# Moving the decode-stream differential-attention outputs (`o8`) out of the `attn` region into the idle halves of `gain` and `scaled`, with their stores to `mix_d`

A Trainium2 kernel in raw Bass, reviewed for correctness before it was run.

## The reference

~~~python
import math
import jax, jax.numpy as jnp
from jax import lax
import numpy as np
D_MODEL = 1024
BATCH = 1
SEQ = 1024
DEPTH = 1
DEC_BATCH = 8
DEC_SEQ = 16
PAST_LEN = 512
CHUNK = 64
HEAD_DIM = 64
A_HEADS = 8
A_KV_HEADS = 2
A_GROUP = A_HEADS // A_KV_HEADS
WINDOW = 128
WINDOW_CHUNKS = WINDOW // CHUNK
B_HEADS = 4
B_VDIM = 2 * HEAD_DIM
N_MEM = 256
X_HEADS = 4
X_HEAD_DIM = D_MODEL // X_HEADS
D_FF = 4 * D_MODEL
ROPE_THETA = 10000.0
EPS = 1e-6
Q_BLOCK = 128
A_Q = A_HEADS * HEAD_DIM
A_KV = A_KV_HEADS * HEAD_DIM
B_QK = B_HEADS * 2 * HEAD_DIM
B_V = B_HEADS * B_VDIM
D_IN = A_Q + 2 * A_KV + 2 * B_QK + B_V
D_MIX = A_Q + B_V
kernel_name = "hybrid_swa_sink_diffattn_stream_step"
def rmsnorm(x, g):
    xf = x.astype(jnp.float32)
    y = xf * lax.rsqrt(jnp.mean(xf * xf, axis=-1, keepdims=True) + EPS) * g.astype(jnp.float32)
    return y.astype(x.dtype)
def rope(x, pos):
    d = x.shape[-1]
    half = d // 2
    inv = ROPE_THETA ** (-jnp.arange(half, dtype=jnp.float32) * 2.0 / d)
    ang = pos.astype(jnp.float32)[:, None] * inv[None, :]
    shape = (ang.shape[0],) + (1,) * (x.ndim - 3) + (half,)
    cos = jnp.cos(ang).reshape(shape)
    sin = jnp.sin(ang).reshape(shape)
    xf = x.astype(jnp.float32)
    x1, x2 = xf[..., :half], xf[..., half:]
    return jnp.concatenate([x1 * cos - x2 * sin, x2 * cos + x1 * sin], axis=-1).astype(x.dtype)
def project(xn, w_in, pos):
    b, s = xn.shape[:2]
    p = xn @ w_in
    cuts = [A_Q, A_Q + A_KV, A_Q + 2 * A_KV, A_Q + 2 * A_KV + B_QK, A_Q + 2 * A_KV + 2 * B_QK]
    qa, ka, va, qb, kb, vb = jnp.split(p, cuts, axis=-1)
    qa = rope(qa.reshape(b, s, A_HEADS, HEAD_DIM), pos)
    ka = rope(ka.reshape(b, s, A_KV_HEADS, HEAD_DIM), pos)
    va = va.reshape(b, s, A_KV_HEADS, HEAD_DIM)
    qb = rope(qb.reshape(b, s, B_HEADS, 2, HEAD_DIM), pos)
    kb = rope(kb.reshape(b, s, B_HEADS, 2, HEAD_DIM), pos)
    vb = vb.reshape(b, s, B_HEADS, B_VDIM)
    return qa, ka, va, qb, kb, vb
def swa_core(q, k, v, mask, sink):
    s = jnp.einsum('bnqkgd,bnskd->bnkgqs', q, k).astype(jnp.float32) * (HEAD_DIM ** -0.5)
    s = jnp.where(mask[None, :, None, None], s, -jnp.inf)
    sk = sink.astype(jnp.float32)[None, None, :, :, None, None]
    m = jnp.maximum(jnp.max(s, axis=-1, keepdims=True), sk)
    p = jnp.exp(s - m)
    denom = jnp.sum(p, axis=-1, keepdims=True) + jnp.exp(sk - m)
    w = (p / denom).astype(v.dtype)
    return jnp.einsum('bnkgqs,bnskd->bnqkgd', w, v)
def swa_prompt(qa, ka, va, sink):
    b, s = qa.shape[:2]
    nc = s // CHUNK
    qc = qa.reshape(b, nc, CHUNK, A_KV_HEADS, A_GROUP, HEAD_DIM)
    padw = ((0, 0), (WINDOW_CHUNKS, 0), (0, 0), (0, 0), (0, 0))
    kp = jnp.pad(ka.reshape(b, nc, CHUNK, A_KV_HEADS, HEAD_DIM), padw)
    vp = jnp.pad(va.reshape(b, nc, CHUNK, A_KV_HEADS, HEAD_DIM), padw)
    kband = jnp.concatenate([kp[:, j:j + nc] for j in range(WINDOW_CHUNKS + 1)], axis=2)
    vband = jnp.concatenate([vp[:, j:j + nc] for j in range(WINDOW_CHUNKS + 1)], axis=2)
    jchunk = jnp.arange((WINDOW_CHUNKS + 1) * CHUNK) // CHUNK
    valid = (jnp.arange(nc)[:, None] - WINDOW_CHUNKS + jchunk[None, :]) >= 0
    mask = jnp.broadcast_to(valid[:, None, :], (nc, CHUNK, valid.shape[1]))
    o = swa_core(qc, kband, vband, mask, sink.reshape(A_KV_HEADS, A_GROUP))
    return o.reshape(b, s, A_Q)
def swa_sample(qa, ka, va, ck, cv, sink):
    b, q = qa.shape[:2]
    k_all = jnp.concatenate([ck, ka], axis=1)
    v_all = jnp.concatenate([cv, va], axis=1)
    mask = jnp.ones((1, q, k_all.shape[1]), dtype=bool)
    o = swa_core(qa.reshape(b, 1, q, A_KV_HEADS, A_GROUP, HEAD_DIM), k_all[:, None], v_all[:, None],
                 mask, sink.reshape(A_KV_HEADS, A_GROUP))
    return o.reshape(b, q, A_Q), k_all[:, -WINDOW:], v_all[:, -WINDOW:]
def diff_core(q, k, v, mask, lam):
    s = jnp.einsum('bqhcd,bkhcd->bhcqk', q, k).astype(jnp.float32) * (HEAD_DIM ** -0.5)
    s = jnp.where(mask, s, -jnp.inf)
    p = jax.nn.softmax(s, axis=-1)
    a = p[:, :, 0] - lam * p[:, :, 1]
    return jnp.einsum('bhqk,bkhe->bqhe', a.astype(v.dtype), v)
def diff_prompt(qb, kb, vb, lam):
    b, s = qb.shape[:2]
    nqb = s // Q_BLOCK
    qblk = jnp.moveaxis(qb.reshape(b, nqb, Q_BLOCK, B_HEADS, 2, HEAD_DIM), 1, 0)
    kchunk = jnp.arange(s) // CHUNK
    def blk(args):
        i, qi = args
        qchunk = (i * Q_BLOCK + jnp.arange(Q_BLOCK)) // CHUNK
        mask = kchunk[None, :] <= qchunk[:, None]
        return diff_core(qi, kb, vb, mask, lam)
    o = lax.map(blk, (jnp.arange(nqb), qblk))
    return jnp.moveaxis(o, 0, 1).reshape(b, s, B_HEADS, B_VDIM)
def diff_sample(qb, kb, vb, ck, cv, lam):
    k_all = jnp.concatenate([ck, kb], axis=1)
    v_all = jnp.concatenate([cv, vb], axis=1)
    mask = jnp.ones((qb.shape[1], k_all.shape[1]), dtype=bool)
    return diff_core(qb, k_all, v_all, mask, lam)
def mem_kv(mem, g_mem, w_xkv):
    b, n = mem.shape[:2]
    kv = (rmsnorm(mem, g_mem) @ w_xkv).reshape(b, n, 2, X_HEADS, X_HEAD_DIM)
    return kv[:, :, 0], kv[:, :, 1]
def cross_attn(hn, mk, mv, w_xq, w_xo):
    b, s = hn.shape[:2]
    q = (hn @ w_xq).reshape(b, s, X_HEADS, X_HEAD_DIM)
    sc = jnp.einsum('bqhd,bkhd->bhqk', q, mk).astype(jnp.float32) * (X_HEAD_DIM ** -0.5)
    p = jax.nn.softmax(sc, axis=-1).astype(mv.dtype)
    o = jnp.einsum('bhqk,bkhd->bqhd', p, mv).reshape(b, s, D_MODEL)
    return o @ w_xo
def sq_relu_mlp(hn, w_up, w_down):
    return jnp.square(jax.nn.relu(hn @ w_up)) @ w_down
def setup_inputs(seed: int = 0) -> dict:
    key = jax.random.key(seed)
    ks = jax.random.split(key, 32)
    f32 = jnp.float32
    nrm = lambda k, shape, scale: jax.random.normal(k, shape, f32) * scale
    gain = lambda k, shape: 1.0 + 0.02 * jax.random.normal(k, shape, f32)
    return {
        "x_prompt": nrm(ks[0], (BATCH, SEQ, D_MODEL), 1.0),
        "x_sample": nrm(ks[1], (DEC_BATCH, DEC_SEQ, D_MODEL), 1.0),
        "cache_swa_k": nrm(ks[2], (DEPTH, DEC_BATCH, WINDOW, A_KV_HEADS, HEAD_DIM), 1.0),
        "cache_swa_v": nrm(ks[3], (DEPTH, DEC_BATCH, WINDOW, A_KV_HEADS, HEAD_DIM), 1.0),
        "cache_diff_k": nrm(ks[4], (DEPTH, DEC_BATCH, PAST_LEN, B_HEADS, 2, HEAD_DIM), 1.0),
        "cache_diff_v": nrm(ks[5], (DEPTH, DEC_BATCH, PAST_LEN, B_HEADS, B_VDIM), 1.0),
        "cache_mem_k": nrm(ks[6], (DEPTH, DEC_BATCH, N_MEM, X_HEADS, X_HEAD_DIM), 1.0),
        "cache_mem_v": nrm(ks[7], (DEPTH, DEC_BATCH, N_MEM, X_HEADS, X_HEAD_DIM), 1.0),
        "mem_prompt": nrm(ks[8], (BATCH, N_MEM, D_MODEL), 1.0),
        "g_attn": gain(ks[9], (DEPTH, D_MODEL)),
        "w_in": nrm(ks[10], (DEPTH, D_MODEL, D_IN), D_MODEL ** -0.5),
        "a_sinks": nrm(ks[11], (DEPTH, A_HEADS), 1.0),
        "lam_q1": nrm(ks[12], (DEPTH, HEAD_DIM), 0.1),
        "lam_k1": nrm(ks[13], (DEPTH, HEAD_DIM), 0.1),
        "lam_q2": nrm(ks[14], (DEPTH, HEAD_DIM), 0.1),
        "lam_k2": nrm(ks[15], (DEPTH, HEAD_DIM), 0.1),
        "g_subln": gain(ks[16], (DEPTH, B_VDIM)),
        "w_out": nrm(ks[17], (DEPTH, D_MIX, D_MODEL), D_MIX ** -0.5),
        "g_mem": gain(ks[18], (DEPTH, D_MODEL)),
        "w_xkv": nrm(ks[19], (DEPTH, D_MODEL, 2 * D_MODEL), D_MODEL ** -0.5),
        "g_cross": gain(ks[20], (DEPTH, D_MODEL)),
        "w_xq": nrm(ks[21], (DEPTH, D_MODEL, D_MODEL), D_MODEL ** -0.5),
        "w_xo": nrm(ks[22], (DEPTH, D_MODEL, D_MODEL), D_MODEL ** -0.5),
        "g_mlp": gain(ks[23], (DEPTH, D_MODEL)),
        "w_up": nrm(ks[24], (DEPTH, D_MODEL, D_FF), D_MODEL ** -0.5),
        "w_down": nrm(ks[25], (DEPTH, D_FF, D_MODEL), D_FF ** -0.5),
        "g_final": gain(ks[26], (D_MODEL,)),
    }
def reference(x_prompt, x_sample, cache_swa_k, cache_swa_v, cache_diff_k, cache_diff_v, cache_mem_k, cache_mem_v,
              mem_prompt, g_attn, w_in, a_sinks, lam_q1, lam_k1, lam_q2, lam_k2, g_subln, w_out, g_mem, w_xkv,
              g_cross, w_xq, w_xo, g_mlp, w_up, w_down, g_final):
    f32 = jnp.float32
    pos_p = jnp.arange(x_prompt.shape[1])
    pos_s = PAST_LEN + jnp.arange(x_sample.shape[1])
    hp, hs = x_prompt, x_sample
    p_swa_k, p_swa_v, p_diff_k, p_diff_v, p_mem_k, p_mem_v = [], [], [], [], [], []
    s_swa_k, s_swa_v, s_diff_k, s_diff_v = [], [], [], []
    for l in range(DEPTH):
        lam_init = 0.8 - 0.6 * math.exp(-0.3 * l)
        lam = (jnp.exp(jnp.sum(lam_q1[l].astype(f32) * lam_k1[l].astype(f32)))
               - jnp.exp(jnp.sum(lam_q2[l].astype(f32) * lam_k2[l].astype(f32))) + lam_init)
        qa, ka, va, qb, kb, vb = project(rmsnorm(hp, g_attn[l]), w_in[l], pos_p)
        oa = swa_prompt(qa, ka, va, a_sinks[l])
        ob = rmsnorm(diff_prompt(qb, kb, vb, lam), g_subln[l]) * (1.0 - lam_init)
        ob = ob.reshape(hp.shape[0], hp.shape[1], B_V)
        hp = hp + jnp.concatenate([oa, ob], axis=-1) @ w_out[l]
        mk, mv = mem_kv(mem_prompt, g_mem[l], w_xkv[l])
        hp = hp + cross_attn(rmsnorm(hp, g_cross[l]), mk, mv, w_xq[l], w_xo[l])
        hp = hp + sq_relu_mlp(rmsnorm(hp, g_mlp[l]), w_up[l], w_down[l])
        p_swa_k.append(ka[:, -WINDOW:]); p_swa_v.append(va[:, -WINDOW:])
        p_diff_k.append(kb); p_diff_v.append(vb)
        p_mem_k.append(mk); p_mem_v.append(mv)
        qa, ka, va, qb, kb, vb = project(rmsnorm(hs, g_attn[l]), w_in[l], pos_s)
        oa, nk, nv = swa_sample(qa, ka, va, cache_swa_k[l], cache_swa_v[l], a_sinks[l])
        ob = rmsnorm(diff_sample(qb, kb, vb, cache_diff_k[l], cache_diff_v[l], lam), g_subln[l]) * (1.0 - lam_init)
        ob = ob.reshape(hs.shape[0], hs.shape[1], B_V)
        hs = hs + jnp.concatenate([oa, ob], axis=-1) @ w_out[l]
        hs = hs + cross_attn(rmsnorm(hs, g_cross[l]), cache_mem_k[l], cache_mem_v[l], w_xq[l], w_xo[l])
        hs = hs + sq_relu_mlp(rmsnorm(hs, g_mlp[l]), w_up[l], w_down[l])
        s_swa_k.append(nk); s_swa_v.append(nv)
        s_diff_k.append(kb); s_diff_v.append(vb)
    y_prompt = rmsnorm(hp, g_final)
    y_sample = rmsnorm(hs, g_final)
    return (y_prompt, y_sample,
            jnp.stack(p_swa_k), jnp.stack(p_swa_v), jnp.stack(p_diff_k), jnp.stack(p_diff_v),
            jnp.stack(p_mem_k), jnp.stack(p_mem_v),
            jnp.stack(s_swa_k), jnp.stack(s_swa_v), jnp.stack(s_diff_k), jnp.stack(s_diff_v))
_drawn_inputs = setup_inputs
def setup_inputs(seed=0):
    import zlib
    import numpy as np
    out = dict(_drawn_inputs(seed))
    spreads = {}
    factors = {'g_attn': 2.848,
     'a_sinks': 8.0,
     'lam_q2': 8.0,
     'g_subln': 5.172,
     'g_mem': 2.902,
     'g_cross': 8.0,
     'g_mlp': 3.461,
     'g_final': 2.788}
    for name, (base, spread) in spreads.items():
        noise = np.random.default_rng([zlib.crc32(name.encode()), seed]).standard_normal(out[name].shape)
        drawn = base * np.exp(spread * noise) if base else spread * noise
        out[name] = __import__('jax').numpy.asarray(drawn.astype(out[name].dtype))
    for name, factor in factors.items():
        out[name] = (out[name] * factor).astype(out[name].dtype)
    return out
~~~

## The kernel before

This version read memory that it had not written, or went out of bounds:

~~~text
RuntimeError: Attempt to read data for sbuf tensor attn (id: 56) accessed memory that's potentially conflicting with
  - h (line 105, 
~~~

Parts that the change does not touch are left out, as marked.

~~~python
from contextlib import ExitStack
import concourse.bass as bass
from concourse import mybir
F32 = mybir.dt.float32
F32R = mybir.dt.float32r
ALU = mybir.AluOpType
ACT = mybir.ActivationFunctionType
AX = mybir.AxisListType
P = 128
D = 1024
KD = D // P
SEQ, DECB, DECS = 1024, 8, 16
PT = SEQ // P
TT = PT + 1
TOK = TT * P
HD = 64
EPS = 1e-6
NMEM = 256
MT = NMEM // P
UC = 256
UE = KD * UC
DFF = 4 * D
GF = 2
NG = DFF // (GF * P)
CH = 3 * P
NC3 = TOK // CH
NEG = -1e30
LAM_INIT = 0.2
PAST = 512
SWA = [("swa", t, kv) for t in range(PT) for kv in range(2)]
SWAS = [("swas", b, 0) for b in range(DECB)]
DIFF = [("diff", hd, t) for hd in range(4) for t in ([0, 1, *range(PT - 1, 1, -1)] if hd == 3 else range(PT))]
DIFFS = [("diffs", b, 0) for b in range(DECB)]
CROSS = [("cross", t, pair) for t in range(PT) for pair in range(2)]
CROSSS = [("crosss", pr, 0) for pr in range(DECB // 2)]
MIXED = [s for n, c in enumerate(CROSS) for s in ([c, CROSSS[n // 4]] if n % 4 == 1 else [c])]
_after = [s for s in DIFF if s[2] in (1, 3, 5)][:DECB]
MIXED_DIFF = [s for d in DIFF for s in ([d, DIFFS[_after.index(d)]] if d in _after else [d])]
STEPS = SWA + SWAS + MIXED_DIFF + MIXED
I_SWAS = len(SWA)
I_DIFF = I_SWAS + len(SWAS)
I_X = I_DIFF + len(MIXED_DIFF)
I_END = len(STEPS)
STEP_NO = {s: i for i, s in enumerate(STEPS)}
DIFF_NO = {STEP_NO[s]: n for n, s in enumerate(DIFF)}
I_LAST = STEP_NO[DIFFS[-1]]
HALVES = {"swa": 2, "swas": 1, "diff": 2, "diffs": 1, "cross": 1, "crosss": 1}
# ... lines 48 to 59 left out
H_AT = running(HALVES[s[0]] for s in STEPS)
G_AT = running(turn_groups(s) for s in STEPS)
PREP = {i: [] for i in range(-2, I_END)}
# ... lines 63 to 73 left out
for _g in range(4):
    for _b in range(1, DECB):
        PREP[STEP_NO[DIFFS[_b]] - 5 + _g].append((("kc_diff", 4 * _b + _g), 7))
    for _h in range(1, 4):
        PREP[STEP_NO[("diff", _h, 0)] - 5 + _g].append((("head", 4 * _h + _g), 7))
PREP[I_LAST + 5].append((("mix8", 0), 7))
for _m in range(DECB + 1):
    for _g in range(4):
        _i = -2 if _m < 3 else STEP_NO[CROSSS[(_m - 3) // 2]] + (4 * ((_m - 3) % 2) + _g) // 2
        PREP[_i].append((("k_x", 4 * _m + _g), 2 + _g % 2))
_ORDER = [-1, *range(I_X), -2, *range(I_X, I_END)]
PREP_LIST = [(i, what, bank) for i in _ORDER for what, bank in PREP[i]]
PREP_NO = {what: n for n, (_, what, _) in enumerate(PREP_LIST)}
def prep_before_on_bank(n):
    return max((m for m in range(n) if PREP_LIST[m][2] == PREP_LIST[n][2]), default=None)
def build(nc, a, o):
    ctx = ExitStack()
    with ctx:
        def dram(name, shape):
            return nc.dram_tensor(name, shape, F32).ap()
        def sb(name, shape, dt=F32):
            return ctx.enter_context(nc.sbuf_tensor(name, shape, dt))
        def region(*sets):
            out = []
            for n, tensors in enumerate(sets):
                guards = [nc.sbuf_tensor(*t) for t in tensors]
# ... lines 100 to 106 left out
        def sem(name):
            return ctx.enter_context(nc.semaphore(name))
        q_swa_d = dram("q_swa_d", [TOK, 512])
        q_diff_d = dram("q_diff_d", [TOK, 512])
        kv_swa_d = dram("kv_swa_d", [TOK, 256])
        mix_d = dram("mix_d", [TOK, D])
        qx_d = dram("qx_d", [D, TOK])
        h1_d = dram("h1_d", [TOK, D])
        (raw_parts,), (w_raw,) = region([("raw_parts", [P, 4, SEQ], F32R)], [("w_raw", [P, 2, UE], F32)])
        (w_idle,), (w_hi, w_lo) = region(
            [("w_idle", [P, 6, UE], F32)], [("w_hi", [P, 3, UE], F32R), ("w_lo", [P, 3, UE], F32R)])
        (scaled_part,), (scaled,) = region([("scaled_part", [P, SEQ], F32R)], [("scaled", [P, 2, D], F32)])
        gain = sb("gain", [P, D])
        ident = sb("ident", [P, P])
        sumsq = sb("sumsq", [P, 40])
        rstd = sb("rstd", [P, 40])
        mhalf = sb("mhalf", [P, DECB])
        pick = sb("pick", [P, 64])
        pick_c = sb("pick_c", [P, 2, 64])
# ... lines 126 to 135 left out
        neg_sink_row = sb("neg_sink_row", [P, 1])
        subln = sb("subln", [P, P])
        negmax = sb("negmax", [P, 4, 4])
        den = sb("den", [P, 4, 4])
# ... lines 140 to 144 left out
        orstd = sb("orstd", [P, 4, 4])
        osum8 = sb("osum8", [P, DECB])
        ovar8 = sb("ovar8", [P, DECB])
        orstd8 = sb("orstd8", [P, DECB])
        oscale = sb("oscale", [P, 4])
        junk = sb("junk", [P, P])
        (q_raw,), (ostage, heads_t), (qx_stage,), (p_x, pt_x, zx, oc), (sq, hid_hi, hid_lo) = region(
            [("q_raw", [P, TT, 512], F32)],
            [("ostage", [P, 4, 256], F32), ("heads_t", [P, 3, SEQ], F32R)],
            [("qx_stage", [P, 4, CH], F32)],
            [("p_x", [P, 2, 512], F32), ("pt_x", [P, 2, 512], F32), ("zx", [P, KD, DECB, 32], F32),
             ("oc", [P, 2, 256], F32)],
            [("sq", [P, 2, GF, CH], F32), ("hid_hi", [P, 2, GF, CH], F32R), ("hid_lo", [P, 2, GF, CH], F32R)])
        with nc.sbuf_tensor("attn", [P, 27 * D], F32) as attn:
            pass
        with nc.sbuf_tensor("attn_r", [P, 27 * D], F32R) as attn_r:
            pass
        (x_in, rope_tab, rope_a, rope_b, _, stage), (v_x, kt_x, v_x2), (h,) = region(
            [("x_in", [P, 4, D], F32), ("rope_tab", [P, TT * 96], F32), ("rope_a", [P, 2, UC], F32),
             ("rope_b", [P, 2, UC], F32), ("between", [P, 8064 - 5984], F32), ("stage", [P, 4, UC], F32)],
            [("v_x", [P, 2, MT, D], F32), ("kt_x", [P, 2, KD, NMEM], F32), ("v_x2", [P, D], F32)],
            [("h", [P, TT, D], F32)])
        (xt_hi, xt_lo), = region(
            [("xt_hi", [P, KD, TOK], F32R), ("xt_lo", [P, KD, TOK], F32R)])
        def part(offset, *shape):
            n = 1
            for x in shape:
                n *= x
            v = attn[:, offset:offset + n]
            if len(shape) == 2:
                return v.rearrange("p (a b) -> p a b", a=shape[0])
            if len(shape) == 3:
                return v.rearrange("p (a b c) -> p a b c", a=shape[0], b=shape[1])
            return v
        kv_all = part(0, TT, 256)
        qt_swa = part(2304, 4, TOK)
        kt_swa = part(6912, TOK)
        zd = part(2304, DECB, 4, 32)
        o8 = part(3328, DECB, P)
        kt8 = part(6400, 4, P)
        probs = part(8064, 2, 2048)
        turned = part(12160, 2, 1024)
        Y = 14208
        kc_diff = [part(Y + 2048 * p, 4, 512) for p in range(2)]
        ktc_diff = [part(Y + 4096 + 2048 * p, 4, 512) for p in range(2)]
        q8, k8 = part(Y + 6144, 512), part(Y + 6656, 512)
        vc_diff = [part(Y + 8192 + 2048 * p, 4, 512) for p in range(2)]
        vn_diff = [part(Y + 12288 + 512 * p, 512) for p in range(2)]
        zs = part(Y + 8192, DECB, P)
        kc_swa = part(Y + 9216, DECB, P)
        vc_swa = part(Y + 10240, DECB, P)
        ktc_swa = part(Y + 11264, DECB, P)
        vn_swa = part(Y + 12288, DECB, P)
        head_q, head_k = (w_idle[:, 1, SEQ * n:SEQ * (n + 1)].rearrange("p (t d) -> p t d", t=PT) for n in range(2))
        head_v = [w_idle[:, 4, SEQ * n:SEQ * (n + 1)].rearrange("p (t d) -> p t d", t=PT) for n in range(2)]
        q_head = [(heads_t[:, 0, :], heads_t[:, 1, :]), (raw_parts[:, 0, :], raw_parts[:, 1, :])]
        k_head = [(heads_t[:, 2, :], scaled_part[:, :]), (raw_parts[:, 2, :], raw_parts[:, 3, :])]
        k_head_lo = [attn_r[:, 0:SEQ], attn_r[:, 8064 - SEQ:8064]]
        mix8 = scaled[:, 1, :]
        mix_t = gain[:, :].rearrange("p (k t) -> p k t", k=KD)
        kraws = [w_raw[:, n, :].rearrange("p (t n) -> p t n", t=MT) for n in range(2)]
        free_hi, free_lo = w_idle[:, 0, :], w_idle[:, 3, :]
        def v_mem(m, kb):
            if m == 0:
                return v_x[:, 0, kb, :]
            return (v_x[:, 1, kb, :], free_hi[:, kb * D:(kb + 1) * D], (v_x2, gain)[kb][:, :])[(m - 1) % 3]
        def k_mem(m):
            if m == 0:
                return kt_x[:, 0]
            return (kt_x[:, 1], free_lo.rearrange("p (k n) -> p k n", k=KD))[(m - 1) % 2]
        def k_raw(m, kb):
            return v_mem(3, kb) if m == 0 else kraws[(m - 1) % 2][:, kb, :]
        def sem_of(sems, m):
            n = len(sems) - 1
            return (sems[n], 1) if m == 0 else (sems[(m - 1) % n], (m - 1) // n + 1)
        qx = [scaled[:, p, :].rearrange("p (k t) -> p k t", k=KD) for p in range(2)]
        banks = ctx.enter_context(nc.psum_tensor("banks", [P, 8 * 512], F32))
        ps = [banks[:, 512 * i:512 * i + 512] for i in range(8)]
# ... lines 223 to 285 left out
        s_mix8 = sem("s_mix8")
        s_mix8d = sem("s_mix8d")
        s_up = sem("s_up")
        s_relu = sem("s_relu")
# ... lines 290 to 298 left out
        U_KV, U_IN, U_OUT, U_XQ, U_XO, U_MLP = 0, 8, 17, 21, 25, 29
# ... lines 300 to 302 left out
        Q_KV, Q_IN, Q_OUT, Q_XQ, Q_XO = 0, 16, 97, 133, 157
        Q_END = Q_XO + 4 * TT
        F_MEM, F_N1, F_MIX, F_N2, F_N3, F_FIN = 0, 2, 11, 20, 29, 38
        IN_TILES = [*range(MT, TT), *range(MT)]
# ... lines 307 to 310 left out
        def wview(buf, u):
            return buf[:, wslot(u), :].rearrange("p (k n) -> p k n", k=KD)
        def last_step(u):
            if u < U_IN:
# ... lines 315 to 373 left out
        OSTORED = [*range(I_SWAS), *DIFF_NO]
# ... lines 375 to 419 left out
        def sample_columns(xt, pair):
            return xt[:, :, SEQ + 32 * pair:SEQ + 32 * pair + 32].rearrange("p (h b) t -> p b h t", b=2)
        def turned_back(i):
            return out_bank(i)[:, 0:256].rearrange("p (b h t) -> p b h t", b=2, h=4)
        PHASES = ((-1, 0, I_X), (-2, I_X, I_END))
        block = ctx.enter_context(nc.Block())
        @block.sync
        def _(sp):
            def load_unit(u):
                if u >= 2:
                    sp.wait_ge(s_wlo, u - 1)
                sp.dma_start(w_raw[:, u % 2, :].rearrange("p (k n) -> p k n", k=KD), units[u])\
                    .then_inc(s_raw[u % 2], 16)
            def load_tile(f, src):
# ... lines 434 to 436 left out
            def load_gain(name):
                g = a[name] if name == "g_final" else a[name][0]
                sp.dma_start(gain[:, :], g.partition_broadcast(P)).then_inc(s_gain, 16)
            def x_tile(t):
                return x_prompt[t * P:(t + 1) * P, :] if t < PT else x_sample
# ... lines 442 to 452 left out
            sp.dma_start(sink[:, :], a["a_sinks"][0].partition_broadcast(P)).then_inc(s_const, 16)
            sp.dma_start(sink_row[:, :], a["a_sinks"][0].unsqueeze(1).to_broadcast([8, DECS])).then_inc(s_const, 16)
            sp.dma_start(subln[:, :], a["g_subln"][0].partition_broadcast(P)).then_inc(s_const, 16)
            for t in range(2):
                load_tile(F_N1 + t, x_tile(IN_TILES[t]))
# ... lines 458 to 475 left out
            sp.dma_start(vc_swa, a["cache_swa_v"].rearrange("l b s h d -> s (l b) (h d)")).then_inc(s_swa_in, 16)
            sp.dma_start(vn_swa[0:DECS], kv_swa_d[SEQ:TOK, P:2 * P].rearrange("(b q) n -> q b n", q=DECS))\
                .then_inc(s_swa_in, 16)
            def load_stream_keys(b):
# ... lines 480 to 483 left out
            def load_stream_values(b):
                sp.wait_ge(s_av, I_DIFF if b < 2 else STEP_NO[DIFFS[b - 2]] + 1)
                sp.dma_start(vc_diff[b % 2], a["cache_diff_v"][0, b].rearrange("(t p) h d -> p t (h d)", p=P))\
                    .then_inc(s_vd[b % 2], 16)
                sp.dma_start(vn_diff[b % 2][0:DECS], dv_s[b * DECS:(b + 1) * DECS, :]).then_inc(s_vd[b % 2], 16)
            def load_head_queries_keys(hd):
                if hd >= 1:
                    sp.wait_ge(s_prep, PREP_NO[("head", 4 * hd - 1)] + 1)
                cs = slice(hd * P, (hd + 1) * P)
                for dst, src in ((head_q, q_diff_d[0:SEQ, cs]), (head_k, dk_p[:, cs])):
                    sp.dma_start(dst, src.rearrange("(t p) n -> p t n", p=P)).then_inc(s_head_in[hd % 2], 16)
            def load_head_values(hd):
                if hd >= 2:
# ... lines 497 to 502 left out
            load_stream_keys(0)
            sp.dma_start(q8, q_diff_d[SEQ:TOK, :]).then_inc(s_q8, 16)
            sp.dma_start(k8, dk_s).then_inc(s_q8, 16)
            load_head_values(0)
# ... lines 507 to 521 left out
            load_stream_values(5)
            load_stream_keys(7)
            load_stream_values(6)
            load_stream_values(7)
            load_head_queries_keys(3)
            load_head_values(3)
            sp.wait_ge(s_out, I_LAST + 1)
            sp.wait_ge(s_av, STEP_NO[("diff", 2, PT - 1)] + 1)
            for t in range(PT - 2):
                sp.dma_start(h[:, t, :], x_tile(t)).then_inc(s_h, 16)
            def load_mix(t):
                f = F_MIX + t
                if t < PT:
                    i = STEP_NO[("diff", 3, t)]
                    sp.wait_ge(s_ostore[slot_of(i)], 16 * (ostore_no[i] // 4 + 1))
                if t >= 2:
                    sp.wait_ge(s_tr, 2 * (f - 1))
                sp.dma_start(scaled[:, f % 2, :], mix_d[t * P:(t + 1) * P, :]).then_inc(s_mix[f % 2], 16)
            sp.wait_ge(s_mix8d, 16 * 5)
            load_gain("g_cross")
            load_mix(0)
            load_mix(1)
            sp.wait_ge(s_av, I_X)
            sp.wait_ge(s_out, I_X)
            for t in range(PT - 2, TT):
                sp.dma_start(h[:, t, :], x_tile(t)).then_inc(s_h_late, 16)
            for t in range(2, TT):
                load_mix(t)
                if t in (3, 5):
                    load_unit(U_OUT + 2 + (t - 3) // 2)
            load_unit(U_XQ)
            load_unit(U_XQ + 1)
            sp.wait_ge(s_evac, Q_XQ)
            sp.dma_start(h1_d.rearrange("(t p) n -> p t n", p=P), h[:, :, :]).then_inc(s_h1, 16)
            def load_memory_keys(m):
                if m >= 3:
                    sp.wait_ge(s_prep, PREP_NO[("k_x", 4 * (m - 2) + 3)] + 1)
# ... lines 559 to 597 left out
            load_memory_values(3)
            for p in range(1, DECB // 2):
                load_queries(2 * p)
                load_memory_values(2 * p + 2)
# ... lines 602 to 619 left out
            def load_up(g):
                sp.wait_ge(s_wlo, g * 2 + (U_MLP - 1))
                sp.dma_start(w_raw[:, 1, :].rearrange("p (k n) -> p k n", k=KD),
                             up_rows[:, :, bass.ds(g * UC, UC)]).then_inc(s_raw[1], 16)
            def load_down(g):
# ... lines 625 to 634 left out
            for t in range(TT):
                sp.wait_ge(s_y, t + 1)
                dst = y_prompt[t * P:(t + 1) * P, :] if t < PT else y_sample
                sp.dma_start(dst, h[:, t, :]).then_inc(s_yd[t % 2], 16)
            sp.wait_ge(s_yd[0], 16 * 5)
            sp.wait_ge(s_yd[1], 16 * 4)
        @block.gpsimd
        def _(pool):
            pool.memset(mhalf[:, :], -0.5).then_inc(s_mhalf, 1)
            pool.wait_ge(s_mhalf, 1)
            for dst, src in ((sk_s, "cache_swa_k"), (sv_s, "cache_swa_v")):
                old = a[src].rearrange("l b s h d -> (l b) s (h d)")
                pool.dma_start(dst[:, 0:P - DECS, :], old[:, DECS:P, :]).then_inc(s_cache, 16)
            def rsqrt(f):
                n = norm_no(f)
# ... lines 650 to 653 left out
            def store(q):
                pool.wait_ge(s_evac, q + 1)
                src = stage if q < Q_XQ else qx_stage
                for dst, part in stores(q):
                    staged = src[:, q % 4, part]
                    if len(dst.shape) == 3 and dst.shape[0] == P:
                        staged = staged.rearrange("p (g d) -> p g d", d=HD)
                    pool.dma_start(dst, staged).then_inc(s_store[q % 4], 16)
            for f in range(MT):
                rsqrt(f)
# ... lines 664 to 681 left out
            def store_heads(i):
                kind, x, y = STEPS[i]
                pool.wait_ge(s_out, i + 1)
                if kind == "swa":
                    dst = mix_d[x * P:(x + 1) * P, y * 256:(y + 1) * 256]
                else:
                    dst = mix_d[y * P:(y + 1) * P, 512 + x * P:512 + (x + 1) * P]
                k = slot_of(i)
                pool.dma_start(dst, ostage[:, k, 0:dst.shape[1]]).then_inc(s_ostore[k], 16)
            for i in range(I_X + 3):
                if i == I_SWAS + 1:
                    pool.wait_ge(s_sc, H_AT[I_SWAS])
                    pool.memset(zd, 0.0).then_inc(s_zero, 1)
                if i == I_LAST + 9:
                    pool.wait_ge(s_mix8q, 1)
                    pool.tensor_scalar(ovar8[:, :], osum8[:, :], 1.0 / P, EPS, ALU.mult, ALU.add).then_inc(s_mix8v, 1)
                    pool.wait_ge(s_mix8v, 1)
                    pool.tensor_tensor(orstd8[:, :], ovar8[:, :], mhalf[:, :], ALU.pow).then_inc(s_mix8r, 1)
                if i == I_LAST + 12:
                    pool.wait_ge(s_prepev, PREP_NO[("mix8", 0)] + 1)
                    pool.dma_start(mix_d[SEQ:TOK, 0:512], mix8[:, 0:512]).then_inc(s_mix8d, 16)
                    pool.wait_ge(s_mix8, 1)
                    for hd in range(4):
                        pool.dma_start(mix_d[SEQ:TOK, 512 + hd * P:512 + (hd + 1) * P].rearrange("(b q) d -> q b d", q=DECS),
                                       o8[32 * hd:32 * hd + DECS, :, :]).then_inc(s_mix8d, 16)
                if i >= 3 and STEPS[i - 3][0] == "diff":
                    head_scale(i - 3)
                if i >= 3 and i - 3 in ostore_no:
                    store_heads(i - 3)
            for t in range(TT):
                rsqrt(F_N2 + t)
            for q in range(Q_XQ, Q_XO):
                store(q)
            for t in range(TT):
                rsqrt(F_N3 + t)
            for t in range(TT):
                rsqrt(F_FIN + t)
            pool.wait_ge(s_cache, 32)
            for i in range(4):
                pool.wait_ge(s_store[i], store_count[i])
        @block.scalar
        def _(act):
            def copy(out, in_, **kw):
# ... lines 725 to 730 left out
            def square(f):
# ... lines 732 to 736 left out
                if f >= F_FIN + 2:
                    act.wait_ge(s_sq, n - 1)
                nc.scalar.activation(scaled[:, f % 2, :], feed_source(f), ACT.Square,
                                     accum_out=sumsq[:, n:n + 1]).then_inc(s_sq, 1)
            def turned_hi(f, tok):
                for j in range(2):
# ... lines 743 to 766 left out
            def prep_out(n):
# ... lines 768 to 773 left out
                elif what == "q_swa":
                    act.wait_ge(s_zero, 1)
                    for hd in range(8):
                        rows = slice(64 * (hd // 4), 64 * (hd // 4) + 64)
                        last = copy(zs[rows, :, 16 * hd:16 * hd + 16],
                                    blocks[rows, hd % 4, :].rearrange("p (b q) -> p b q", q=DECS), scale=HD ** -0.5)
                elif what == "k_swa":
                    w = min(4, TT - 4 * k) * P
# ... lines 782 to 784 left out
                elif what == "head":
                    hd, g = divmod(k, 4)
                    for c in range(2):
                        rows = slice(64 * c, 64 * c + 64)
                        dst = (q_head if g < 2 else k_head)[hd % 2][c]
                        last = copy(dst[rows, 512 * (g % 2):512 * (g % 2) + 512], src[rows],
                                    scale=HD ** -0.5 if g < 2 else 1.0)
                    last.then_inc(s_headhi, 1)
                    return
                elif what == "q8":
                    act.wait_ge(s_zero, 2)
                    for hd in range(4):
                        for c in range(2):
                            rows = slice(64 * c, 64 * c + 64)
                            last = copy(zd[rows, :, hd, 16 * c:16 * c + 16],
                                        blocks[rows, hd, :].rearrange("p (b q) -> p b q", q=DECS), scale=HD ** -0.5)
                elif what == "k8":
                    last = copy(kt8, blocks)
                elif what == "mix8":
                    last = copy(mix8[:, 512 * k:512 * k + 512], src)
                elif what == "kc_diff":
                    b, kb = divmod(k, 4)
# ... lines 807 to 812 left out
            def turned_out(i):
                kind, x, y = STEPS[i]
                dst = turned[:, i % 2, :] if i < I_X else pt_x[:, i % 2, :]
                if i >= 2:
                    act.wait_ge(s_av, i - 1)
                for g in range(turn_groups(STEPS[i])):
# ... lines 819 to 821 left out
                    if kind == "swas":
                        copy(dst[:, 0:P], src[:, 0:P])
                        last = copy(dst[0:DECS, P:2 * P], src[0:DECS, P:2 * P])
                    elif kind == "diffs":
                        copy(dst[:, 0:256], src[:, 0:256])
                        last = copy(dst[0:DECS, 256:320], src[0:DECS, 256:320])
                    else:
                        w = 512
                        if kind == "diff":
                            w = min(4, y + 1 - 4 * g) * P
                        if kind == "crosss":
                            w = 256
                        last = copy(dst[:, 512 * g:512 * g + w], src[:, 0:w])
                    last.then_inc(s_at, 1)
            def exps(i, between):
# ... lines 837 to 842 left out
                for j in range(HALVES[kind]):
                    s, p = score_parts(i, j), prob_parts(i, j)
                    act.wait_ge(s_negmax, H_AT[i] + j + 1)
                    for g in range(s.shape[1]):
                        c = s.shape[1] * j + g
                        bias = negmax[:, i % 4, c:c + 1]
                        last = nc.scalar.activation(p[:, g, :], s[:, g, :], ACT.Exp, bias=bias,
                                                    accum_out=den[:, i % 4, c:c + 1])
                        if kind in ("swa", "swas"):
                            sk = sink[:, 4 * y + c:4 * y + c + 1] if kind == "swa" else sink_row[:, :]
# ... lines 853 to 856 left out
            def out_act(i):
                kind, x, y = STEPS[i]
                if kind == "diff":
                    act.wait_ge(s_av, i + 1)
                    nc.scalar.activation(junk[:, :], out_bank(i)[:, 0:P], ACT.Square, scale=rden[:, i % 4, 0:1],
                                         accum_out=osum[:, i % 4, 0:1]).then_inc(s_osq, 1)
                if kind == "cross":
                    act.wait_ge(s_av, i + 1)
                    copy(xt_hi[:, 4 * y:4 * y + 4, x * P:(x + 1) * P],
                         out_bank(i).rearrange("p (k t) -> p k t", k=4)).then_inc(s_ohi, 1)
                if kind == "crosss":
                    act.wait_ge(s_oct, x + 1)
                    copy(sample_columns(xt_hi, x), turned_back(i)).then_inc(s_ohi, 1)
            def attention(before, first, end):
                for what, _ in PREP[before]:
                    prep_out(PREP_NO[what])
                for i in range(first, end + 3):
                    if i == I_LAST + 8:
                        act.wait_ge(s_out, I_LAST + 1)
                        for b in range(DECB):
                            last = nc.scalar.activation(junk[:, :], o8[:, b, :], ACT.Square, accum_out=osum8[:, b:b + 1])
                        last.then_inc(s_mix8q, 1)
                    def outputs():
                        if first <= i - 2 < end and STEPS[i - 2][0] != "crosss":
                            out_act(i - 2)
                    if first <= i - 3 < end and STEPS[i - 3][0] == "crosss":
                        out_act(i - 3)
                    if first <= i - 2 < end:
                        turned_out(i - 2)
                    if i < end:
                        for what, _ in PREP[i][:1]:
                            prep_out(PREP_NO[what])
                        exps(i, outputs)
                        for what, _ in PREP[i][1:]:
                            prep_out(PREP_NO[what])
                    else:
                        outputs()
            attention(*PHASES[0])
            for t in range(TT):
# ... lines 896 to 926 left out
            def hidden_hi(ci, parity, free):
# ... lines 928 to 933 left out
                for b in range(GF):
                    act.wait_ge(s_relu, ci * 2 + (b + 1))
                    nc.scalar.activation(hid_hi[:, parity, b, :], sq[:, parity, b, :], ACT.Square).then_inc(s_hhi, 1)
            def final_square(t):
                act.wait_ge(s_hadd, NG * 18 - 18 + 2 * (t + 1))
# ... lines 939 to 962 left out
        def _(dve):
            V = nc.vector
# ... lines 965 to 973 left out
            def scale(f, gains):
                n = norm_no(f)
                dve.wait_ge(s_rstd, n + 1)
                dve.wait_ge(s_gain, 16 * gains)
                V.scalar_tensor_tensor(scaled[:, f % 2, :], feed_source(f), rstd[:, n:n + 1], gain[:, :],
                                       ALU.mult, ALU.mult).then_inc(s_xs, 1)
            def turned_lo(f, tok):
# ... lines 981 to 988 left out
            def finish_projection(q):
                bank = ps[q % 4]
                dve.wait_ge(s_gemm, q + 1)
                if q >= 4:
# ... lines 993 to 996 left out
                if not n:
                    V.tensor_copy(stage[:, q % 4, :], bank[:, 0:UC]).then_inc(s_evac, 1)
                    return
                hh = n // HD
# ... lines 1001 to 1008 left out
                if n < UC:
                    V.tensor_copy(stage[:, q % 4, n:UC], bank[:, n:UC]).then_inc(s_rope, 1)
                rope_steps[0] += 2 + (n < UC)
                dve.wait_ge(s_rope, rope_steps[0])
                V.tensor_tensor(stage[:, q % 4, 0:n], ra, rb, ALU.add).then_inc(s_evac, 1)
            def add_residual(q, first):
                c, t = divmod(q - first, TT)
                dst = h[:, t, c * UC:(c + 1) * UC]
                dve.wait_ge(s_gemm, q + 1)
                V.tensor_tensor(dst, dst, ps[q % 4][:, 0:UC], ALU.add).then_inc(s_evac, 1)
            def stage_cross_queries(q):
                dve.wait_ge(s_gemm, q + 1)
# ... lines 1021 to 1033 left out
            V.tensor_scalar(neg_sink_row[:, :], sink_row[:, :], -1.0, None, ALU.mult)
            V.tensor_scalar(subln[:, :], subln[:, :], 1.0 - LAM_INIT, None, ALU.mult)
            dve.wait_ge(s_lame, 1)
            row(V.scalar_tensor_tensor(neg_lam[:, :], lam_e[:, 1:2], LAM_INIT, lam_e[:, 0:1], ALU.subtract, ALU.subtract))
# ... lines 1038 to 1107 left out
            def out_dve(i):
                kind, x, y = STEPS[i]
                bank = out_bank(i)
                if kind in ("swa", "swas", "diffs"):
                    dve.wait_ge(s_av, i + 1)
                if i in ostore_no and ostore_no[i] >= 4:
                    dve.wait_ge(s_ostore[slot_of(i)], 16 * (ostore_no[i] // 4))
                if kind == "swa":
                    last = V.tensor_tensor(ostage[:, slot_of(i), :].rearrange("p (g d) -> p g d", g=4),
                                           bank.rearrange("p (g d) -> p g d", g=4),
                                           rden[:, i % 4, 0:4].unsqueeze(2).to_broadcast([P, 4, HD]), ALU.mult)
                elif kind == "diff":
                    dve.wait_ge(s_oscale, DIFF_NO[i] + 1)
                    last = V.scalar_tensor_tensor(ostage[:, slot_of(i), 0:P], bank[:, 0:P], oscale[:, i % 4:i % 4 + 1],
                                                  subln[:, :], ALU.mult, ALU.mult)
                elif kind == "swas":
                    for kv in range(2):
                        for par in range(2):
                            src = bank[64 * kv:64 * kv + 64, 0:P].rearrange("p (j r q) -> p j r q", r=2, q=DECS)
                            last = V.tensor_copy(
                                mix_t[64 * par:64 * par + 64, 2 * kv:2 * kv + 2, x * DECS:(x + 1) * DECS],
                                src[:, 2 * kv:2 * kv + 2, par, :])
                elif kind == "diffs":
                    last = V.tensor_copy(o8[:, x, :], bank[:, 0:P])
                else:
                    dve.wait_ge(s_ohi, i - I_X + 1)
                    if kind == "cross":
                        src = bank.rearrange("p (k t) -> p k t", k=4)
                        where = (slice(None), slice(4 * y, 4 * y + 4), slice(x * P, (x + 1) * P))
                        last = V.tensor_tensor(xt_lo[where], src, xt_hi[where].bitcast(F32), ALU.subtract)
                    else:
                        last = V.tensor_tensor(sample_columns(xt_lo, x), turned_back(i),
                                               sample_columns(xt_hi, x).bitcast(F32), ALU.subtract)
                last.then_inc(s_out, 1)
            def own_stream(i):
                x = STEPS[i][1]
                o, bank = oc[:, x % 2, :], out_bank(i)
                dve.wait_ge(s_av, i + 1)
                row(V.tensor_scalar(o, bank[:, 0:256], side[:, 0:1], None, ALU.mult))
                V.scalar_tensor_tensor(o, bank[:, 256:512], side[:, 1:2], o, ALU.mult, ALU.add).then_inc(s_oc, 1)
            def head_low(n):
                k = PREP_LIST[n][1][1]
# ... lines 1150 to 1152 left out
                dve.wait_ge(s_headhi, k + 1)
                for c in range(2):
                    rows, others = slice(64 * c, 64 * c + 64), slice(64 - 64 * c, 128 - 64 * c)
                    if g < 2:
                        q = q_head[hd % 2][c]
                        last = V.scalar_tensor_tensor(q[others, cs], src[rows], HD ** -0.5, q[rows, cs].bitcast(F32),
                                                      ALU.mult, ALU.subtract)
                    else:
                        kk = k_head[hd % 2][c]
                        V.tensor_copy(kk[others, cs], kk[rows, cs].bitcast(F32))
                        last = V.tensor_tensor(k_head_lo[hd % 2][rows, cs], src[rows], kk[rows, cs].bitcast(F32),
                                               ALU.subtract)
                last.then_inc(s_prepev, 1)
            def attention(before, first, end):
                for i in range(first, end + 3):
                    if i == I_LAST + 10:
                        dve.wait_ge(s_mix8r, 1)
                        for b in range(DECB):
                            last = V.scalar_tensor_tensor(o8[:, b, :], o8[:, b, :], orstd8[:, b:b + 1], subln[:, :],
                                                          ALU.mult, ALU.mult)
                        last.then_inc(s_mix8, 1)
                    if i == first == I_X:
                        row(V.memset(zx[:, :, :, :], 0.0))
                        dve.wait_ge(s_qx[0], 16)
                        src = qx[0].rearrange("p k (b r q) -> p k b r q", r=2, q=DECS)
                        for r in range(2):
                            V.tensor_copy(zx[:, :, r::2, 16 * r:16 * r + 16], src[:, :, :, r, :]).then_inc(s_zx, 1)
                    ahead = int(i < end and STEPS[i][0] == "diff")
                    if ahead:
                        row_max(i, [0])
                    if first <= i - 3 < end:
                        out_dve(i - 3)
                    if first <= i - 1 < end:
                        combine(i - 1)
                    if i < end:
                        row_max(i, range(ahead, HALVES[STEPS[i][0]]))
                        for what, _ in PREP[i]:
# ... lines 1190 to 1252 left out
            def final_scale(t):
                n = norm_no(F_FIN + t)
                dve.wait_ge(s_rstd, n + 1)
                dve.wait_ge(s_gain, 16 * 5)
                V.scalar_tensor_tensor(h[:, t, :], h[:, t, :], rstd[:, n:n + 1], gain[:, :],
                                       ALU.mult, ALU.mult).then_inc(s_y, 1)
            def add_down(ci, odd, c, after=None):
                for d in range(6):
                    t, half = 3 * c + d // 2, d % 2
                    dst = h[:, t, 512 * half:512 * half + 512]
                    dve.wait_ge(s_down, ci * 6 + (d + 1))
                    V.tensor_tensor(dst, dst, ps[4 + (6 * (3 * odd + c) + d) % 4], ALU.add).then_inc(s_hadd, 1)
                    if after is not None and d in after:
                        after[d]()
# ... lines 1267 to 1644 left out
_INS = ['x_prompt', 'x_sample', 'cache_swa_k', 'cache_swa_v', 'cache_diff_k', 'cache_diff_v', 'cache_mem_k',
        'cache_mem_v', 'mem_prompt', 'g_attn', 'w_in', 'a_sinks', 'lam_q1', 'lam_k1', 'lam_q2', 'lam_k2', 'g_subln',
        'w_out', 'g_mem', 'w_xkv', 'g_cross', 'w_xq', 'w_xo', 'g_mlp', 'w_up', 'w_down', 'g_final']
_OUTS = [('y_prompt', (1, SEQ, D)), ('y_sample', (DECB, DECS, D)),
# ... lines 1649 to 1653 left out
def _constants():
# ... lines 1655 to 1657 left out
    pos = np.concatenate([np.arange(SEQ), np.tile(PAST + np.arange(DECS), DECB)]).astype(np.float32)
# ... lines 1659 to 1667 left out
def kernel(**inputs):
# ... lines 1669 to 1675 left out
    for name, x in given.items():
        arrays[f"in_{name}"] = x
        a[name] = nc.dram_tensor(f"in_{name}", x.shape, mybir.dt.from_np(x.dtype), kind="ExternalInput").ap()
    for name, shape in _OUTS:
        o[name] = nc.dram_tensor(f"out_{name}", shape, F32, kind="ExternalOutput").ap()
# ... lines 1681 to 1684 left out
~~~

## The change

The residual tiles `h` are loaded early over the front of `attn`, so the eight sample-stream outputs `o8` can no longer live there. The change places them in memory that is idle during the attention phase. Streams 0 to 3 go to the upper half of `gain`, whose lower half keeps `mix_t`, and streams 4 to 7 go to the upper half of `mix8`. The stores to `mix_d` become two per head, one per half, and the wait before `gain` and `scaled` are reused counts nine DMAs.

~~~diff
--- before.py
+++ after.py
@@ -179,9 +179,8 @@
         kv_all = part(0, TT, 256)
         qt_swa = part(2304, 4, TOK)
         kt_swa = part(6912, TOK)
         zd = part(2304, DECB, 4, 32)
-        o8 = part(3328, DECB, P)
         kt8 = part(6400, 4, P)
         probs = part(8064, 2, 2048)
         turned = part(12160, 2, 1024)
         Y = 14208
@@ -200,9 +199,11 @@
         q_head = [(heads_t[:, 0, :], heads_t[:, 1, :]), (raw_parts[:, 0, :], raw_parts[:, 1, :])]
         k_head = [(heads_t[:, 2, :], scaled_part[:, :]), (raw_parts[:, 2, :], raw_parts[:, 3, :])]
         k_head_lo = [attn_r[:, 0:SEQ], attn_r[:, 8064 - SEQ:8064]]
         mix8 = scaled[:, 1, :]
-        mix_t = gain[:, :].rearrange("p (k t) -> p k t", k=KD)
+        mix_t = gain[:, 0:512].rearrange("p (k t) -> p k t", k=4)
+        o8 = [half[:, 512:1024].rearrange("p (b d) -> p b d", b=4)[:, b, :] for half in (gain, mix8) for b in range(4)]
+        o8_rows = [half[:, 512:1024].rearrange("p (b d) -> p b d", b=4) for half in (gain, mix8)]
         kraws = [w_raw[:, n, :].rearrange("p (t n) -> p t n", t=MT) for n in range(2)]
         free_hi, free_lo = w_idle[:, 0, :], w_idle[:, 3, :]
         def v_mem(m, kb):
             if m == 0:
@@ -536,9 +537,9 @@
                     sp.wait_ge(s_ostore[slot_of(i)], 16 * (ostore_no[i] // 4 + 1))
                 if t >= 2:
                     sp.wait_ge(s_tr, 2 * (f - 1))
                 sp.dma_start(scaled[:, f % 2, :], mix_d[t * P:(t + 1) * P, :]).then_inc(s_mix[f % 2], 16)
-            sp.wait_ge(s_mix8d, 16 * 5)
+            sp.wait_ge(s_mix8d, 16 * 9)
             load_gain("g_cross")
             load_mix(0)
             load_mix(1)
             sp.wait_ge(s_av, I_X)
@@ -701,10 +702,11 @@
                     pool.wait_ge(s_prepev, PREP_NO[("mix8", 0)] + 1)
                     pool.dma_start(mix_d[SEQ:TOK, 0:512], mix8[:, 0:512]).then_inc(s_mix8d, 16)
                     pool.wait_ge(s_mix8, 1)
                     for hd in range(4):
-                        pool.dma_start(mix_d[SEQ:TOK, 512 + hd * P:512 + (hd + 1) * P].rearrange("(b q) d -> q b d", q=DECS),
-                                       o8[32 * hd:32 * hd + DECS, :, :]).then_inc(s_mix8d, 16)
+                        dst = mix_d[SEQ:TOK, 512 + hd * P:512 + (hd + 1) * P].rearrange("(h b q) d -> h q b d", h=2, q=DECS)
+                        for n in range(2):
+                            pool.dma_start(dst[n], o8_rows[n][32 * hd:32 * hd + DECS]).then_inc(s_mix8d, 16)
                 if i >= 3 and STEPS[i - 3][0] == "diff":
                     head_scale(i - 3)
                 if i >= 3 and i - 3 in ostore_no:
                     store_heads(i - 3)
@@ -873,9 +875,9 @@
                 for i in range(first, end + 3):
                     if i == I_LAST + 8:
                         act.wait_ge(s_out, I_LAST + 1)
                         for b in range(DECB):
-                            last = nc.scalar.activation(junk[:, :], o8[:, b, :], ACT.Square, accum_out=osum8[:, b:b + 1])
+                            last = nc.scalar.activation(junk[:, :], o8[b], ACT.Square, accum_out=osum8[:, b:b + 1])
                         last.then_inc(s_mix8q, 1)
                     def outputs():
                         if first <= i - 2 < end and STEPS[i - 2][0] != "crosss":
                             out_act(i - 2)
@@ -1127,9 +1129,9 @@
                             last = V.tensor_copy(
                                 mix_t[64 * par:64 * par + 64, 2 * kv:2 * kv + 2, x * DECS:(x + 1) * DECS],
                                 src[:, 2 * kv:2 * kv + 2, par, :])
                 elif kind == "diffs":
-                    last = V.tensor_copy(o8[:, x, :], bank[:, 0:P])
+                    last = V.tensor_copy(o8[x], bank[:, 0:P])
                 else:
                     dve.wait_ge(s_ohi, i - I_X + 1)
                     if kind == "cross":
                         src = bank.rearrange("p (k t) -> p k t", k=4)
@@ -1167,9 +1169,9 @@
                 for i in range(first, end + 3):
                     if i == I_LAST + 10:
                         dve.wait_ge(s_mix8r, 1)
                         for b in range(DECB):
-                            last = V.scalar_tensor_tensor(o8[:, b, :], o8[:, b, :], orstd8[:, b:b + 1], subln[:, :],
+                            last = V.scalar_tensor_tensor(o8[b], o8[b], orstd8[:, b:b + 1], subln[:, :],
                                                           ALU.mult, ALU.mult)
                         last.then_inc(s_mix8, 1)
                     if i == first == I_X:
                         row(V.memset(zx[:, :, :, :], 0.0))
~~~

## The check

The check is the build for the chip, then a run in the instruction-level simulator with its race detector on. The run must end, and the outputs must be finite and agree with the reference within bounds. The ways it can end:

A. it passes
B. a data race: two accesses to the same memory (SBUF, PSUM or DRAM) that nothing orders, a PSUM bank conflict among them
C. a semaphore race: a wait that different increments can meet, or an increment or clear that is not ordered with a wait and can change what the wait sees
D. deadlock or hang: instructions wait on each other for ever, whether the build finds the cycle, the simulator stops, or the run times out
E. NaN or inf turns up in an output or on the way
F. wrong values: finite, but they differ from the reference by more than the check allows
G. a read of memory that was never written or still holds another tile's data, or an access out of bounds
H. the build refuses the kernel: no space, an operand or instruction that the hardware rules do not allow, or a check of the builder such as low-precision accumulation
I. the chip stops the program with an error

## The review, before the run

**The old conflict.** `attn` and `h` start at the same address. The early loop `for t in range(PT - 2)` writes h columns 0 to 6143, and the old `o8` sat at 3328 to 4351.
- - Other parts of `attn` in that range are `kv_all`, `qt_swa`, `zd` (2304 to 3327) and `k_head_lo[0]` (0 to 1023).
- `zd` is finished by `s_out >= I_LAST + 1`. Head 2, the last user of `k_head_lo[0]`, is finished by the wait on `("diff", 2, PT - 1)`.
- Head 3 uses `attn_r[7040:8064]`, and `kt8` starts at 6400. Both lie above the early loads, so nothing else there is read late.

**New home in `gain`.** The swas branch indexes `mix_t` blocks `2 * kv:2 * kv + 2` with kv below 2. Four blocks of 128 columns are enough, so columns 512 to 1023 are free. The last `scale` with `g_attn` precedes attention on DVE. `g_cross` is loaded only after `s_mix8d`.

**New home in `scaled[:, 1, 512:1024]`.** `scaled_part` covers only `scaled[:, 0, :]`. The ACT mix8 copy has k = 0 and writes columns 0 to 511. Transposes of the earlier tiles finished before attention. `load_mix(0)` has f = 11 and therefore overwrites slot 1, but it follows the `s_mix8d` wait. `load_mix(1)` overwrites `scaled_part`, whose last user is head 2, already waited for.

**Counts.** One mix8 store plus 4 × 2 o8 stores makes nine DMAs, or 144. This matches `16 * 9`, which only the full total can meet.

**Ordering of `o8`.**
- DVE writes `o8[x]` and increments `s_out`; ACT waits for `I_LAST + 1`.
- ACT increments `s_mix8q`, and Pool computes through `s_mix8v` to `s_mix8r`.
- DVE scales in place and increments `s_mix8`; Pool then stores.

**Deadlock.**
- I_X is I_LAST + 13.
- The ACT squares at +8 need DVE work from +3. Pool at +9 needs those squares.
- DVE at +9 needs the Pool scale from +9, and DVE at +10 needs `s_mix8r` from +9.
- Pool at +12 needs `s_mix8` from DVE at +10. No cycle appears.

**Shapes.** `"(h b q) d -> h q b d"` with h = 2 and q = 16 gives b = 4. Both `dst[n]` and `o8_rows[n][32 * hd:32 * hd + DECS]` are [16, 4, 128], and stream 4n + b lands on its own rows. Each `o8[b]` is a [P, 128] view, `mix8` is defined before it is used, and every visible use of `o8` has been converted.

**Numerics.** The arithmetic is unchanged. Rows 16 to 31 of each quadrant appear to be unused and are never stored. The same full `bank[:, 0:P]` copy precedes the old failing read, so it had already executed.

**Least trusted place.** The ACT loop writes `junk[:, :]` eight times in a row with no wait between the squares. The first of them also follows the `junk` write of `out_act(I_LAST + 5)` with nothing to order the two.
- Elsewhere same-engine reuse is guarded: `act.wait_ge(s_sq, n - 1)` protects `scaled` in the final squares, and `row(V.memset(zx...))` waits before the copies.
- If the detector reports a write after a write on one in-order engine, this loop fails.
- Ordinary successive `out_act` writes are ordered through `turned_out`, `s_at` and `s_av`, so they settle nothing.
- No byte of `junk` is ever read, and ACT is a strict FIFO according to the Trainium skill (TensorE: Matmul & The Clock Gate), so the values are safe.

A second doubt is that the old run stopped at or near the first late `o8` read. The early `load_mix` path and the head 3 order were therefore probably not exercised to the end. By reading they hold: `load_mix(2)` waits for the last diff step, and slot reuse of `ostage` covers the older stores.

Chances: A 0.50, B 0.29, C 0.02, D 0.04, E 0.02, F 0.05, G 0.05, H 0.02, I 0.01.

Forecast: A

## The result

The version failed with a data race.

~~~text
RaceCondition: Single-core race (core 0)
WRITE(junk) without proper synchronization with prior op WRITE(junk) which is Activation instruction #477, but this WRITE is only synchronized with Activation instructions through #475.
Prior Instruction I-2057 : ACT Activation wait:S[s_av]>=57 out=[dt.float32@junk_set:[[128, 128], [1, 128]], dt.float32@osum_set:[[16, 128], [1, 1]]] in=[dt.float32@banks_set+3072:[[4096, 128], [1, 128]], 0, dt.float32@rden_set:[[16, 128], [1, 1]], 0] func=ActivationFunctionType.Square  update:S[s_osq]++1
Current Instruction I-2061 : ACT Activation wait:S[s_out]>=52 out=[dt.float32@junk_set:[[128, 128], [1, 128]], dt.float32@osum8_set:[[8, 128], [1, 1]]] in=[dt.float32@gain_set+512:[[1024, 128], [1, 128]], 0, 1, 0] func=ActivationFunctionType.Square 
~~~

## The repair

A later version passed the same check. Against the failing version:

~~~diff
--- before.py
+++ after.py
@@ -688,19 +688,19 @@
                 else:
                     dst = mix_d[y * P:(y + 1) * P, 512 + x * P:512 + (x + 1) * P]
                 k = slot_of(i)
                 pool.dma_start(dst, ostage[:, k, 0:dst.shape[1]]).then_inc(s_ostore[k], 16)
             for i in range(I_X + 3):
                 if i == I_SWAS + 1:
                     pool.wait_ge(s_sc, H_AT[I_SWAS])
                     pool.memset(zd, 0.0).then_inc(s_zero, 1)
                 if i == I_LAST + 9:
-                    pool.wait_ge(s_mix8q, 1)
+                    pool.wait_ge(s_mix8q, DECB)
                     pool.tensor_scalar(ovar8[:, :], osum8[:, :], 1.0 / P, EPS, ALU.mult, ALU.add).then_inc(s_mix8v, 1)
                     pool.wait_ge(s_mix8v, 1)
                     pool.tensor_tensor(orstd8[:, :], ovar8[:, :], mhalf[:, :], ALU.pow).then_inc(s_mix8r, 1)
                 if i == I_LAST + 12:
                     pool.wait_ge(s_prepev, PREP_NO[("mix8", 0)] + 1)
                     pool.dma_start(mix_d[SEQ:TOK, 0:512], mix8[:, 0:512]).then_inc(s_mix8d, 16)
                     pool.wait_ge(s_mix8, 1)
                     for hd in range(4):
                         dst = mix_d[SEQ:TOK, 512 + hd * P:512 + (hd + 1) * P].rearrange("(h b q) d -> h q b d", h=2, q=DECS)
@@ -869,21 +869,24 @@
                 if kind == "crosss":
                     act.wait_ge(s_oct, x + 1)
                     copy(sample_columns(xt_hi, x), turned_back(i)).then_inc(s_ohi, 1)
             def attention(before, first, end):
                 for what, _ in PREP[before]:
                     prep_out(PREP_NO[what])
                 for i in range(first, end + 3):
                     if i == I_LAST + 8:
                         act.wait_ge(s_out, I_LAST + 1)
+                        act.wait_ge(s_prepev, PREP_NO[("mix8", 0)] + 1)
                         for b in range(DECB):
-                            last = nc.scalar.activation(junk[:, :], o8[b], ACT.Square, accum_out=osum8[:, b:b + 1])
-                        last.then_inc(s_mix8q, 1)
+                            if b >= 4:
+                                act.wait_ge(s_mix8q, b - 3)
+                            nc.scalar.activation(mix_t[:, b % 4, :], o8[b], ACT.Square,
+                                                 accum_out=osum8[:, b:b + 1]).then_inc(s_mix8q, 1)
                     def outputs():
                         if first <= i - 2 < end and STEPS[i - 2][0] != "crosss":
                             out_act(i - 2)
                     if first <= i - 3 < end and STEPS[i - 3][0] == "crosss":
                         out_act(i - 3)
                     if first <= i - 2 < end:
                         turned_out(i - 2)
                     if i < end:
                         for what, _ in PREP[i][:1]:
~~~

## Which parts matter

Each of these was run through the same check:

- only the part of the repair at lines 697 to 697 (from `pool.wait_ge(s_mix8q, 1)`) of the failing version: failed with a data race, as before
- only the part of the repair at lines 878 to 880 (from `for b in range(DECB):`) of the failing version: read memory that it had not written, or went out of bounds ("RuntimeError: Attempt to read data for sbuf tensor osum8 (id: 40) accessed memory that's partially uninitialized")

## Why

The fault is in the ACT loop at `if i == I_LAST + 8:`. Each of its eight squares writes `junk[:, :]`, and the only wait in that block is `act.wait_ge(s_out, I_LAST + 1)`.

The message can be placed by counting. There are 16 SWA and 8 SWAS steps, so the diff phase starts at 24. The eighth diffs step follows `("diff", 2, 3)`, which makes I_LAST 51. The current instruction waits for `s_out` at 52, which is I_LAST + 1. It reads `gain` at offset 512, so it is the square of `o8[0]` in trip 59.

The prior instruction waits for `s_av` at 57. That is `act.wait_ge(s_av, i + 1)` in `out_act(56)`, and step 56 is `("diff", 3, 0)`. ACT runs it in trip 58 through `outputs()`. It squares into the same `junk`.

- `out_act(56)` writes `junk` in trip 58 and increments `s_osq`.
- Trip 59 starts with the square loop. Its wait concerns DVE's output of step 51, which was finished long before and says nothing of `out_act(56)`.
- The detector therefore knows ACT's own instructions only through #475, and the earlier `junk` write is #477.

Successive `out_act` calls do not meet this. `turned_out(i)` follows `out_act(i - 1)` on ACT and increments `s_at`. The wait of `out_act(i)` on `s_av` then brings that order back to ACT, provided the attention product waits for `s_at` in the lines left out. The new loop steps outside that chain.

The moved `o8` did not create the fault. The square loop already wrote `junk` before the change. The older run stopped on a read of `attn`; which read is not shown.

The repair that counts is the block from `for b in range(DECB):`. The squares now write `mix_t[:, b % 4, :]`, so they no longer touch the memory of `out_act`. Four blocks serve eight squares. From b = 4 the line `act.wait_ge(s_mix8q, b - 3)` waits for the square that last used the block, and every square now increments `s_mix8q`. This also removes the overlap among the eight squares, which would be the same kind of unordered write; the tool stopped before it could judge them.

The inserted `act.wait_ge(s_prepev, PREP_NO[("mix8", 0)] + 1)` belongs to the new destination. The mix8 preparation appears to take its data from `mix_t` (its TensorE lines are left out), in which case ACT must not overwrite it earlier. The repair without this line was not run.

`pool.wait_ge(s_mix8q, DECB)` is the count that goes with eight increments. Alone it leaves the race as before. The ACT part without it ends with `osum8` "partially uninitialized", because Pool reads all eight columns after one increment. So the ACT part removes the race, the Pool line completes it, and the check needs both.

This is a cure in the detector's terms: the shared bytes are gone, and each reuse has a wait. No printed line reads `junk`, so no change of value is seen to have been at stake.

The evidence does not settle whether a smaller repair would pass, such as a wait on `s_osq` before the loop and one semaphore wait per square with `junk` kept (not run).

## On a chip

Only the checker objects, as far as the printed lines show: both writes come from ScalarE, which the Trainium skill (TensorE: Matmul & The Clock Gate) calls strict FIFO, and no printed line reads `junk`. The sums that matter go to separate tensors, `osum` and `osum8`. No chip run is shown.

## The review in hindsight

The review named the cause and chose another letter. It picked out the eight `junk` writes, and it named the pair that the tool reported: the first square against `out_act(I_LAST + 5)`, "with nothing to order the two". It also saw why ordinary `out_act` writes are ordered.

The step that went wrong was to set this against "ACT is a strict FIFO" and the fact that `junk` is never read. Those facts bear on values. The check asks whether two accesses are ordered, and the review had found that they were not.

The printed code leaned the other way too. `act.wait_ge(s_sq, n - 1)` makes ACT wait for its own earlier square before it writes `scaled` again: same engine, same function, same kind of reuse. The review quoted this line and still forecast a pass. It also judged that the old run stopped at or near the first late `o8` read; on that reading the run could not show the loop had ever been accepted.

The closed points on counts, layout and new addresses are not contradicted by the runs.

## What to carry to other kernels

Treat a scratch output that nobody reads as a buffer like any other: here the race detector reported two writes by one in-order engine because no semaphore carried the first to the second. For each such write, find the last earlier writer and the wait that covers it; a wait on an event of another engine that is older than that write does not.

When a signal moves from the last instruction of a loop to every trip, raise the waiter's count with it, or it can read data that is only partly written. A fault cleared at one read says nothing about instructions that the earlier run may never have got past.
